# A change to a kernel

A Trainium2 kernel in Tile. Each change is traced through the code before it is run; then its result is given, and at the end why.

## The inputs

From the reference program:

~~~python
D_MODEL = 2048
BATCH = 1
SEQ = 256
DEPTH = 1
CTX_LEN = 256
GRID_W = 64
A_HEADS = 8
A_DK = 128
A_DV = 128
A_WIDTH = A_HEADS * A_DK
B_WIDTH = 1024
CONV_W = 3
D_FF = 5632
CHUNK = 64
EPS = 1e-6
REC_COLS = 4 * A_WIDTH
IN_COLS = REC_COLS + A_WIDTH + 3 * B_WIDTH + 2 * D_MODEL
N_META = 16
BLOCK_Q = 128
SB_HEADS = 8
SB_HEAD_DIM = 128
SB_WIDTH = SB_HEADS * SB_HEAD_DIM
DIFF_HEADS = 8
DIFF_QK_DIM = 64
DIFF_V_DIM = 2 * DIFF_QK_DIM
DIFF_QK_WIDTH = DIFF_HEADS * 2 * DIFF_QK_DIM
DIFF_WIDTH = DIFF_HEADS * DIFF_V_DIM
MIX_WIDTH = SB_WIDTH + DIFF_WIDTH
IN_SIZES = (SB_WIDTH, SB_WIDTH, SB_WIDTH, SB_WIDTH,
            DIFF_QK_WIDTH, DIFF_QK_WIDTH, DIFF_WIDTH, DIFF_WIDTH)
IN_WIDTH = 4 * SB_WIDTH + 2 * DIFF_QK_WIDTH + 2 * DIFF_WIDTH
ROPE_THETA = 500000.0
ROT_DIM = DIFF_QK_DIM // 4
RMS_EPS = 1e-6
SUBLN_EPS = 1e-5
_drawn_inputs = setup_inputs
def setup_inputs(seed=0):
    out = dict(first_inputs(seed))
    for name, value in second_inputs(seed + 1).items():
        if name != "x":
            out[name + "_2"] = value
    return out
def setup_inputs(seed=0):
    import zlib
    import numpy as np
    out = dict(_drawn_inputs(seed))
    spreads = {}
    factors = {'ctx': 8.0,
     'c_ctx': 8.0,
     'norm1_g': 6.082,
     'lb_raw': 8.0,
     'a_norm_g': 8.0,
     'norm2_g': 8.0,
     'ffn_db': 8.0,
     'norm_w_2': 3.953,
     'q_norm_w_2': 8.0,
     'k_norm_w_2': 7.693,
     'lambda_q1_2': 4.045,
     'lambda_k1_2': 2.941,
     'subln_w_2': 8.0}
    for name, (base, spread) in spreads.items():
        noise = np.random.default_rng([zlib.crc32(name.encode()), seed]).standard_normal(out[name].shape)
        drawn = base * np.exp(spread * noise) if base else spread * noise
        out[name] = __import__('jax').numpy.asarray(drawn.astype(out[name].dtype))
    for name, factor in factors.items():
        out[name] = (out[name] * factor).astype(out[name].dtype)
    return out
~~~

## The kernel

This version passes the check below. Parts that the changes do not touch are left out, as marked.

~~~python
import numpy as np
import concourse.bass as bass
import concourse.tile as tile
from concourse import mybir
F32 = mybir.dt.float32
F32R = mybir.dt.float32r
I32 = mybir.dt.int32
AF = mybir.ActivationFunctionType
ALU = mybir.AluOpType
D = 2048
NT = 256
FF = 5632
META = 16
TA = META + NT
# ... lines 15 to 22 left out
def _constants():
# ... lines 24 to 37 left out
    ang = (np.arange(TA, dtype=np.float32)[:, None] * inv[None, :]).astype(np.float32).astype(np.float64)
    cs = np.zeros((128, 2, TA), np.float32)
# ... lines 40 to 45 left out
class Source:
# ... lines 47 to 49 left out
    def at(self, k):
        if self.wait is not None:
# ... lines 52 to 59 left out
class Build:
    def __init__(self, tc, nc, I, out):
        self.tc, self.nc, self.I, self.out = tc, nc, I, out
        self.bg = []
# ... lines 64 to 69 left out
        self.ready = set()
# ... lines 71 to 74 left out
    def t4(self, shape=(128, 4, 256), dt=F32, nm="t4_"):
        return self.p4.tile(list(shape), dt, tag="t4", name=self.nm(nm))
    def t2(self, shape=(128, 512), dt=F32, nm="t2_"):
        return self.p2.tile(list(shape), dt, tag="t2", name=self.nm(nm))
    def s1(self, shape, nm="s1_"):
        return self.ps1.tile(list(shape), F32, tag="s1", name=self.nm(nm))
    def bank(self, shape=(128, 512), nm="ps"):
        return self.pp.tile(list(shape), F32, tag="bank", name=self.nm(nm))
    def pump(self, n=1):
        self.late_due += self.late_rate
        while self.late is not None and self.late_due >= 1.0:
            self.late_due -= 1.0
            if next(self.late, 0) is not None:
                self.late = None
        for _ in range(n):
            while self.bg:
                try:
                    next(self.bg[0])
                    break
                except StopIteration:
                    self.bg.pop(0)
# ... lines 96 to 101 stand in the diff
        for kb in range(0, nkt, n):
            raw = self.pw.tile([128, n, w], F32, tag="raw", bufs=self.n_raw, name=self.nm("raw"))
            d = (queue or nc.sync).dma_start(
                out=raw,
                in_=W[r0 + kb * 128:r0 + (kb + n) * 128, c0:c0 + w].rearrange("(k p) f -> p k f", p=128),
            )
            hi = self.pw.tile([128, n, w], F32R, tag="whi", name=self.nm("whi"))
            lo = self.pw.tile([128, n, w], F32R, tag="wlo", name=self.nm("wlo"))
            with self.tc.high_priority(offset=AHEAD):
                a = nc.scalar.activation(out=hi, in_=raw, func=AF.Copy)
                b = nc.vector.tensor_tensor(out=lo, in0=raw, in1=hi.bitcast(F32), op=ALU.subtract)
            if queue is not None:
                if queue is nc.sync:
                    self.tc.keep_in_program_order(d)
                self.tc.keep_in_program_order(a)
                self.tc.keep_in_program_order(b)
            yield kb, hi, lo
    def gemm_ft(self, W, r0, nkt, c0, srcs, n_pump=1):
        g = self.gemm_steps(W, r0, nkt, c0, srcs)
        regs = next(g)
        for _ in g:
            self.pump(n_pump)
        return regs
    def gemm_steps(self, W, r0, nkt, c0, srcs):
        ntot = sum(s.n for s in srcs)
        banks = [self.bank() for _ in range(4)]
        regs = [b[:, 0:ntot] for b in banks]
        yield regs
        for kt, hi, lo in self.blocks(W, r0, nkt, c0):
            self.products(regs, hi, lo, range(4), kt, kt == 0, kt + 2 == nkt, srcs)
            yield
    def gemm_wide(self, W, r0, nkt, c0, src, take=None, n_pump=1, at_once=2):
        o = None
        for u in range(0, 4, at_once):
            banks = [self.bank((128, 2, 256)) for _ in range(at_once)]
            for kt, hi, lo in self.blocks(W, r0, nkt, c0 + 128 * u, n=8 // at_once):
                for w in (hi, lo):
                    for k in range(8 // at_once):
                        first, last = kt + k == 0, kt + k == nkt - 1
                        for j, b in enumerate(banks):
                            wt = w[:, k, j * 128:(j + 1) * 128]
                            if w is hi:
# ... lines 144 to 146 left out
                self.pump(n_pump)
            if take is None and o is None:
                o = self.t4()
            for j, b in enumerate(banks):
                if take is None:
# ... lines 152 to 155 left out
    def join(self, out, p, q):
        self.nc.scalar.activation(out=out, in_=q, func=AF.Copy)
        self.nc.vector.tensor_tensor(out=out, in0=p, in1=out, op=ALU.add)
    def products(self, regs, hi, lo, js, kt, first, last, srcs):
        for w, k in ((w, k) for w in (hi, lo) for k in range(2)):
            for j in js:
                wt = w[:, k, j * 128:(j + 1) * 128]
                off = 0
                for i, s in enumerate(srcs):
                    o = regs[j][:, off:off + s.n]
                    off += s.n
                    fresh = w is hi and first and k == 0 and i == 0
                    end = w is lo and last and k == 1 and i == len(srcs) - 1
                    self.mat(o, wt, s.hi(kt + k), start=fresh, stop=end)
                    if w is hi:
                        self.mat(o, wt, s.lo(kt + k), start=False, stop=False)
    def gemm_tf(self, W, r0, nkt, c0, srcs, n_pump=1):
        nc = self.nc
        banks = [self.bank() for _ in srcs]
        for kt, hi, lo in self.blocks(W, r0, nkt, c0):
# ... lines 176 to 183 left out
            self.pump(n_pump)
        return banks
    def hl(self, n=256):
        return [self.t4((128, 2, 2, n), F32R) for _ in range(2)]
    def split(self, x, hl, a=0):
        n = x.shape[2]
        for i in range(2):
            v, t = x[:, 2 * i:2 * i + 2, :], hl[i]
            hi, lo = t[:, :, 0, a:a + n], t[:, :, 1, a:a + n]
            self.nc.scalar.activation(out=hi, in_=v, func=AF.Copy)
            self.nc.vector.tensor_tensor(out=lo, in0=v, in1=hi.bitcast(F32), op=ALU.subtract)
    def turned(self, tok, fn):
        for b in range(2):
            ps = self.bank((128, 2, 256))
            for k in range(2):
                for i in range(2):
                    c = (2 * b + k) * 128
                    self.nc.tensor.transpose(ps[:, k, i * 128:(i + 1) * 128], tok(i)[:, c:c + 128], self.ident)
            fn(b, ps)
            yield
    def parts(self, x, t):
        self.nc.scalar.activation(out=t[:, :, 0, :], in_=x, func=AF.Copy)
        self.nc.vector.tensor_tensor(out=t[:, :, 1, :], in0=x, in1=t[:, :, 0, :].bitcast(F32), op=ALU.subtract)
    def halves(self, hls, wait=True):
        r = [self.src(hls, i * 128, i * 128 + 128) for i in range(2)]
        if wait:
            def until(k):
                while hls[k // 4][0].name not in self.ready:
                    self.pump()
            for x in r:
                x.wait = until
        return r
    def row(self, ap, c0, n):
        t = self.t4((128, n))
        self.nc.gpsimd.dma_start(out=t, in_=ap[c0:c0 + n].rearrange("(o c) -> o c", o=1).to_broadcast([128, n]))
# ... lines 219 to 223 left out
    def rsqrt_mean(self, out, sums, n, eps):
        nc = self.nc
        parts = out.shape[0]
        x, t = self.t2((parts, out.shape[1])), self.t2((parts, out.shape[1]))
# ... lines 228 to 233 left out
    def rsqrt_rows(self, sqs, pat, n, eps):
        w = sqs[0].shape[-1]
        parts = 32 * len(sqs)
        ps = self.bank((128, w))
        for j, sq in enumerate(sqs):
            self.mat(ps[32 * j:32 * j + 32, :], pat, sq)
        r = self.t2((parts, w))
        self.rsqrt_mean(r, ps[0:parts, :], n, eps)
        return r
    def spread(self, r, j):
        ps = self.bank((128, r.shape[1]))
        self.mat(ps, self.cst[32 * j:32 * j + 32, C_S1:C_S1 + 128], r[32 * j:32 * j + 32, :])
        return ps
    def copies(self, r, n, parts):
        rb = self.t4((128, n, r.shape[1]))
        s = 128 // parts
        for j in range(n):
            for i in range(parts):
                row = 32 * j + 32 // parts * i
                src = r[row:row + 1, :].rearrange("p (o t) -> p o t", o=1).to_broadcast([1, s, r.shape[1]])
                self.nc.gpsimd.dma_start(out=rb[s * i:s * i + s, j, :], in_=src)
# ... lines 255 to 260 stand in the diff
    def run(self):
        tc = self.tc
        with (
            tc.tile_pool(name="const", bufs=1) as self.pc,
            tc.tile_pool(name="pw", bufs=4) as self.pw,
            tc.tile_pool(name="p4", bufs=28) as self.p4,
            tc.tile_pool(name="p2", bufs=10) as self.p2,
            tc.tile_pool(name="ps1", bufs=12) as self.ps1,
            tc.tile_pool(name="pp", bufs=8, space=bass.MemoryType.PSUM) as self.pp,
        ):
            self.vectors()
            self.norm1()
            self.recurrent()
            self.rest()
            self.ffn()
            self.second()
    def vectors(self):
# ... lines 278 to 285 left out
        self.ident = self.cst[:, C_ID:C_ID + 128]
# ... lines 287 to 297 left out
        def load(items, n, col, queue):
            st = self.s1((128, 128), nm="st")
            nc.gpsimd.memset(st, 0.0)
            for r0, nr, ap, c0, w in items:
                queue.dma_start(out=st[r0:r0 + nr, c0:c0 + w], in_=ap)
            return st, n, col
        def turn(st, n, col):
            ps = self.bank((128, 128))
            nc.tensor.transpose(ps[:, 0:n], st[0:n, :], self.ident[0:n, 0:n])
# ... lines 307 to 312 left out
        sg = self.t2((128, 32), nm="sg")
        nc.scalar.activation(out=sg, in_=v[:, V_C:V_C + 32], func=AF.Sigmoid)
# ... lines 315 to 318 left out
        cstat = self.t2((128, 16, 32), nm="cstat")
# ... lines 320 to 322 left out
        def more_loads():
            q = nc.gpsimd
            st = []
            st.append(load([(0, 16, rows(I["final_g"]), 0, 128), (16, 16, rows(I["norm_w_2"][0]), 0, 128),
# ... lines 327 to 333 left out
            st.append(load([(0, 44, rows(I["ffn_db"][0]), 0, 128)], 44, V_DB, q))
            dw = I["ffn_dw"][0].rearrange("y x (r c) -> (y x r) c", c=128)
            for i in range(4):
                st.append(load([(0, 99, dw[99 * i:99 * i + 99], 0, 128)], 99, V_DW + 99 * i, q))
            return st
        def more(st):
# ... lines 340 to 361 left out
            ps = self.bank((128, 2))
# ... lines 363 to 376 left out
    def mod_cols(self, k0, nk, out):
# ... lines 378 to 381 left out
        acc = [self.bank() for _ in range(2 * w // 512)]
        n = 0
        for c0, r in ((D, acc[0][:, 0:w]), (0, acc[-1][:, 512 - w:512])):
            for kb in range(0, 16, nr):
                raw = self.t4((128, nr, w), nm="em")
                nc.sync.dma_start(
                    out=raw, in_=W[kb * 128:(kb + nr) * 128, c0 + k0 * 128:c0 + k0 * 128 + w].rearrange(
                        "(k p) f -> p k f", p=128)
                )
                for j in range(nr):
                    i = (kb + j) % 4
                    self.mat(r[32 * i:32 * i + 32, :], self.cstat[:, kb + j, :], raw[:, j, :],
                             start=(kb + j < 4 and (len(acc) == 2 or c0 == D)), stop=(kb + j >= 12))
# ... lines 395 to 398 left out
        for a in acc:
            ms = self.t2()
            nc.vector.tensor_copy(ms, a)
            ps = self.bank((128, 4, 128))
            for s in range(4):
                nc.tensor.transpose(ps[:, s, :], ms[:, s * 128:(s + 1) * 128], self.ident)
# ... lines 405 to 420 left out
    def norm1(self):
# ... lines 422 to 432 left out
        self.tc.keep_in_program_order(nc.scalar.preload_act_table_set("natural_log_exp_and_others"))
# ... lines 434 to 445 left out
        def turn(si, g):
            xn[si, g] = self.t4()
            for b in range(2):
                ps = self.bank((128, 2, 256))
                for k in range(2):
                    f = 4 * g + 2 * b + k
                    for i in range(2):
                        nc.tensor.transpose(
                            ps[:, k, i * 128:(i + 1) * 128],
                            tok[si, i, f // 8][:, (f % 8) * 128:(f % 8 + 1) * 128], self.ident,
# ... lines 456 to 458 left out
                else:
                    nc.scalar.activation(out=xn[si, g][:, 2 * b:2 * b + 2, :], in_=ps, func=AF.Copy)
# ... lines 461 to 467 left out
        def prepare(k0, nk):
            ab = []
            yield from self.mod_cols(k0, nk, ab)
# ... lines 471 to 482 left out
        for i, _ in enumerate(prepare(*steps[0])):
            if i == 1:
                for _ in turns(0, 1):
# ... lines 486 to 489 left out
        for step, after in zip(steps, steps[1:] + [None]):
# ... lines 491 to 495 left out
            for c0, c1 in zip(self.early_cols, self.early_cols[1:] + (None,)):
                for j, _ in enumerate(self.early_step(c0, *step, ws)):
                    next(nxt, None)
                    next(more, None)
                    if j == 0 and c1:
                        wn = self.early_weights(c1, *step)
                    elif j == 0 and after:
                        for _ in nxt:
# ... lines 504 to 506 left out
            for _ in more:
                pass
    def early_weights(self, c0, k0, nk):
        queue = self.nc.gpsimd if k0 else self.nc.sync
        return list(self.blocks(self.I["w_in"][0], k0 * 128, nk, c0, queue))
    def early_step(self, c0, k0, nk, ws):
        nc = self.nc
        if k0 == 0:
            self.early[c0] = [self.t4(), self.t4()]
        srcs = [self.act(0), self.act(1)]
        for j in range(4):
            ps = self.bank()
# ... lines 519 to 521 left out
            for si in range(2):
                e = self.early[c0][si][:, j, :]
                o = ps[:, si * 256:(si + 1) * 256]
                if k0 == 0:
                    nc.scalar.activation(out=e, in_=o, func=AF.Copy)
# ... lines 527 to 531 left out
    def late_mod(self):
# ... lines 533 to 541 left out
        def total(b, acc):
            if 4 <= b < 12:
                ps = self.bank((128, 4, 128))
                for s in range(4):
                    nc.tensor.transpose(ps[:, s, :], acc[:, s * 128:(s + 1) * 128], self.ident)
# ... lines 547 to 549 left out
            else:
                if b % 2 == 0:
                    self.gate_rows[b // 8].append(self.row(self.I["b_mod"][0], 2 * D + 512 * b, 1024))
                r = self.gate_rows[b // 8][-1][:, (b % 2) * 512:(b % 2) * 512 + 512]
                ps = self.bank()
# ... lines 555 to 559 left out
        for n, b in enumerate(order):
            acc = self.t2()
# ... lines 562 to 583 left out
    def recurrent(self):
# ... lines 585 to 594 left out
        self.gate_rows = ([], [])
        self.late = self.late_mod()
        for g in range(2):
            sg = {}
            vt = None
            for d in range(2):
                c0 = 1024 + 1024 * d + 512 * g
                if c0 in self.early:
                    for si in range(2):
                        sg[d, si] = self.early[c0][si]
                        nc.scalar.activation(out=sg[d, si], in_=sg[d, si], func=AF.Sigmoid)
                else:
                    regs = self.gemm_ft(W, 0, 16, c0, both, n_pump=4)
                    for si in range(2):
                        sg[d, si] = self.t4()
                        for j in range(4):
# ... lines 611 to 616 stand in the diff
                    for si in range(2):
                        vt[si] = self.t4((128, 2, 512))
                        for i in range(2):
                            b = banks[2 * si + i]
                            if i:
                                nc.vector.tensor_copy(vt[si][:, i, :], b)
                            else:
                                nc.scalar.activation(out=vt[si][:, i, :], in_=b, func=AF.Copy)
                self.bg.append(self.ctx_state(g, d, sg[d, 1], vt[1]))
# ... lines 626 to 631 stand in the diff
        nc = self.nc
        k, lf = self.t2((128, 2, 256)), self.t2((128, 2, 256))
        for i in range(2):
            h = 8 * d + 4 * g + 2 * p + i
            s = sg[:, 2 * p + i, :]
            nc.vector.tensor_scalar(out=k[:, i, :], in0=s, scalar1=self.noml[:, h:h + 1],
                                    scalar2=self.oml[:, h:h + 1], op0=ALU.mult, op1=ALU.add)
            nc.scalar.activation(out=lf[:, i, :], in_=s, func=AF.Ln, scale=self.oml[:, h:h + 1],
                                 bias=self.lb[:, h:h + 1])
        return k, lf
    def ctx_state(self, g, d, sg, vt):
        nc = self.nc
        S = self.t2((128, 4, 128), nm="S")
        self.st[g, d] = S
        for p in range(2):
            kk, lf = self.gates(g, d, p, sg)
            lfp = lf.rearrange("p h t -> p (h t)")
            yield
            C = self.t2()
# ... lines 651 to 653 left out
            dec = self.t2((128, 2, 256))
# ... lines 655 to 662 left out
            else:
                X = self.t2((128, 2, 256))
# ... lines 665 to 672 left out
            ps = self.bank((128, 4, 128))
            for h in range(2):
                for c in range(2):
                    nc.tensor.transpose(ps[:, 2 * h + c, :], dec[:, h, c * 128:(c + 1) * 128], self.ident)
            kd = self.t2((128, 4, 128))
            nc.scalar.activation(out=kd, in_=ps, func=AF.Copy)
            yield
            ps = self.bank((128, 2, 128))
# ... lines 681 to 686 left out
    def hgrn(self, g, q, sf, sb, vt):
        nc = self.nc
        on = self.on[g] = self.t4()
        for p in range(2):
            hp = slice(2 * p, 2 * p + 2)
# ... lines 692 to 700 left out
            C, Cb, X = self.t2(), self.t2(), self.t2()
# ... lines 702 to 707 left out
            def scores(K, Q):
                ps = self.bank((128, 2, 2, 128))
                for h in range(2):
                    for c in range(2):
                        s = slice(h * 256 + c * 128, h * 256 + c * 128 + 128)
# ... lines 713 to 746 left out
            ks = self.t2()
# ... lines 748 to 756 left out
            QF, QB = self.t2(), self.t2()
# ... lines 758 to 786 left out
            ps = self.bank((128, 2, 2, 128))
# ... lines 788 to 790 left out
            nc.scalar.activation(
                out=A.rearrange("p h (c two) t -> p h c two t", two=2)[:, :, :, 1, :], in_=ps, func=AF.Copy
            )
            yield
            po = self.bank((128, 2, 256))
# ... lines 796 to 809 left out
        yield
        yield
        r = self.rsqrt_rows([sq[:, j, :] for j in range(4)], self.ones[:, 0:32], 128, EPS)
        for _ in range(3):
            yield
        for j in range(4):
            ps = self.spread(r, j)
            nc.vector.tensor_tensor(out=on[:, j, :], in0=on[:, j, :], in1=ps, op=ALU.mult)
            yield
    def rest(self):
        nc, v = self.nc, self.vec
        W = self.I["w_in"][0]
        ax = [self.act(0, i * 128, i * 128 + 128) for i in range(2)]
        tt, stt = nc.vector.tensor_tensor, nc.vector.scalar_tensor_tensor
        def product(c0, out=None, func=AF.Copy):
            banks = self.gemm_tf(W, 0, 16, c0, ax)
# ... lines 826 to 831 stand in the diff
                tt(out=o[:, i, :], in0=banks[i], in1=o[:, i, :], op=ALU.mult)
        def conv(g, x, cv):
            u = self.t4((128, 4, 258))
            nc.gpsimd.memset(u[:, :, 0:258:257], 0.0)
            yield
            def fn(b, ps):
                nc.scalar.activation(out=u[:, 2 * b:2 * b + 2, 1:257], in_=ps, func=AF.Copy)
            yield from self.turned(lambda i: x[:, i, :], fn)
            for j in range(4):
                w = [v[:, V_SC + 8 * i + 4 * g + j:V_SC + 8 * i + 4 * g + j + 1] for i in range(3)]
                nc.vector.tensor_scalar(out=cv[:, j, :], in0=u[:, j, 0:256], scalar1=w[0], scalar2=None, op0=ALU.mult)
                for i in (1, 2):
                    stt(out=cv[:, j, :], in0=u[:, j, i:i + 256], scalar=w[i], in1=cv[:, j, :],
                        op0=ALU.mult, op1=ALU.add)
                yield
        def branch(x, cv, y):
# ... lines 848 to 852 left out
            yield from self.turned(lambda i: x[:, i, :], fn)
            self.ready.add(y[0].name)
        yb = []
        for g in range(2):
            x, _ = product(6144 + 512 * g)
            times(self.gemm_tf(W, 0, 16, 7168 + 512 * g, ax), x)
            cv = self.t4()
            self.bg.insert(0, conv(g, x, cv))
            x, _ = product(5120 + 512 * g)
            yb.append(self.hl())
            self.bg.insert(0, branch(x, cv, yb[-1]))
        ayb = self.halves(yb)
        mb = []
        for n in range(4):
            sg, _ = product(10240 + 512 * n, func=AF.Sigmoid)
            times(self.gemm_tf(self.I["w_pb"][0], 0, 8, 512 * n, ayb), sg)
            mb.append(sg)
        self.drain()
        def attn(sg, on, y):
# ... lines 872 to 876 left out
            yield from self.turned(lambda i: sg[:, i, :], fn)
            self.ready.add(y[0].name)
        ya = []
        for g in range(2):
            sg, banks = product(4096 + 512 * g, func=AF.Sigmoid)
            times(banks, sg)
            ya.append(self.hl())
            self.bg.append(attn(sg, self.on[g], ya[-1]))
        aya = self.halves(ya)
        def merge(x, y):
# ... lines 887 to 890 left out
            yield from self.turned(lambda i: x[:, i, :], fn)
            self.ready.add(y[0].name)
        mg = []
        for n in range(4):
            sg, _ = product(8192 + 512 * n, func=AF.Sigmoid)
            times(self.gemm_tf(self.I["w_pa"][0], 0, 8, 512 * n, aya), sg)
            tt(out=sg, in0=sg, in1=mb[n], op=ALU.add)
            mg.append(self.hl())
            self.bg.append(merge(sg, mg[-1]))
        self.x = [[self.load_rows(self.I["x"][0], i, h) for h in range(2)] for i in range(2)]
        amg = self.halves(mg)
        while self.n_mod < 12:
            self.pump()
# ... lines 904 to 907 left out
        for n in range(4):
            banks = self.gemm_tf(self.I["w_o"][0], 0, 16, 512 * n, amg)
            if n == 3:
                self.tc.keep_in_program_order(nc.scalar.preload_act_table_set("natural_log_exp_and_others"))
# ... lines 912 to 920 left out
    def squares(self, x, out):
        self.nc.scalar.activation(out=self.t2(), in_=x, func=AF.Square, accum_out=out)
    def add_rows(self, n, banks, rows):
        nc = self.nc
        r = rows[n // 2][:, (n % 2) * 512:(n % 2) * 512 + 512]
        for i, b in enumerate(banks):
            t, x = self.t2(), self.chunk(i, n)
            nc.vector.tensor_tensor(out=t, in0=b, in1=r, op=ALU.mult)
            nc.vector.tensor_tensor(out=x, in0=x, in1=t, op=ALU.add)
    def ffn(self):
        nc, v = self.nc, self.vec
        stt = nc.vector.scalar_tensor_tensor
        hs = [self.hl() for _ in range(4)]
        def normed():
            for n in range(4):
                xs = self.t4((128, 2, 512))
                for i in range(2):
                    nc.scalar.activation(out=xs[:, i, :], in_=self.chunk(i, n), func=AF.Copy,
# ... lines 939 to 950 left out
                for _ in self.turned(lambda i: xs[:, i, :], fn):
# ... lines 952 to 956 left out
        def wait(k):
            while n_made[0] < min(4, k // 4 + 2):
                next(made, None)
# ... lines 960 to 965 left out
        def conv(n, acc, pads, bb, y):
# ... lines 967 to 971 left out
            for t in taps:
                b = self.t2((128, 4, 64), nm="cb")
# ... lines 974 to 984 left out
            nc.scalar.activation(out=sg, in_=acc, func=AF.Sigmoid)
# ... lines 986 to 991 left out
            self.ready.add(y[0].name)
            yield
        def up(n):
# ... lines 995 to 997 left out
            def take(j, p, q):
                f = 4 * n + j
                pad = self.t2((128, 6, 66), nm="pad")
# ... lines 1001 to 1007 left out
                pads.append(pad)
# ... lines 1009 to 1011 left out
            self.bg.append(conv(n, acc, pads, bb, y))
# ... lines 1013 to 1021 left out
        while self.late is not None:
            self.pump()
# ... lines 1024 to 1028 left out
    def second_start(self, down):
        nc, v = self.nc, self.vec
        self.u = [self.hl(TA) for _ in range(4)]
        self.rr = self.pc.tile([128, TA], F32, name="rr")
        self.bg.append(self.meta())
        fg = [self.row(self.I["final_g"], 1024 * h, 1024) for h in range(2)]
        s1, s2 = self.s1((128, 2, 4)), self.s1((128, 2, 4))
        def turn(n):
            yield
            hf = self.t4()
            def fn(b, ps):
# ... lines 1040 to 1042 left out
                nc.vector.tensor_tensor(out=h, in0=ps, in1=w, op=ALU.mult)
                t = self.u[n][b]
                hi, lo = t[:, :, 0, META:TA], t[:, :, 1, META:TA]
                nc.scalar.activation(out=hi, in_=h, func=AF.Copy)
                nc.vector.tensor_tensor(out=lo, in0=h, in1=hi.bitcast(F32), op=ALU.subtract)
            yield from self.turned(lambda i: self.chunk(i, n), fn)
        def fin(n):
            for i in range(2):
                x = self.chunk(i, n)
                self.squares(x, s1[:, i, n:n + 1])
                nc.vector.tensor_tensor(out=x, in0=x, in1=fg[n // 2][:, (n % 2) * 512:(n % 2) * 512 + 512],
                                        op=ALU.mult)
                self.squares(x, s2[:, i, n:n + 1])
            self.bg.append(turn(n))
        down(fin)
        self.r1 = self.pc.tile([128, 2], F32, name="r1")
# ... lines 1059 to 1064 stand in the diff
            yield
            nc.vector.tensor_reduce(out=t, in_=s2, axis=mybir.AxisListType.X, op=ALU.add)
            nc.vector.tensor_tensor(out=t, in0=t, in1=r1, op=ALU.mult)
            nc.vector.tensor_tensor(out=t, in0=t, in1=r1, op=ALU.mult)
            self.rsqrt_mean(t2, t, D, EPS)
            nc.vector.tensor_tensor(out=t2, in0=t2, in1=r1, op=ALU.mult)
            dg = self.t2((128, 256))
            for i in range(2):
                nc.vector.tensor_scalar(out=dg[:, i * 128:(i + 1) * 128], in0=self.ident, scalar1=t2[:, i:i + 1],
                                        scalar2=None, op0=ALU.mult)
            yield
            yield
            ps = self.bank((128, 256))
            self.mat(ps, self.ones, dg)
            nc.vector.tensor_copy(self.rr[:, META:TA], ps)
            nc.vector.tensor_scalar(out=self.rq, in0=ps, scalar1=1.0 / float(np.sqrt(128.0)), scalar2=None,
                                    op0=ALU.mult)
            yield
        self.bg.append(factors())
    def meta(self):
        nc, v = self.nc, self.vec
        sums = self.s1((128, 2, META))
        for h in range(2):
# ... lines 1088 to 1090 left out
            ps = self.bank((128, 8, META))
            for f in range(8):
                nc.tensor.transpose(ps[:, f, :], t[:, f * 128:(f + 1) * 128], self.ident[0:16, 0:16])
            mt = self.s1((128, 8, META))
            nc.vector.tensor_copy(mt, ps)
            sq = self.s1((128, 8, META))
# ... lines 1097 to 1101 left out
            nc.vector.tensor_tensor(out=mt, in0=mt, in1=w.to_broadcast([128, 8, META]), op=ALU.mult)
# ... lines 1103 to 1105 left out
        pn = self.bank((128, META))
# ... lines 1107 to 1109 left out
        self.rsqrt_mean(self.rr[:, 0:META], pn, D, EPS)
        yield
    def second(self):
        nc, I, v = self.nc, self.I, self.vec
        W = I["w_in_2"][0]
        rx = self.rr[:, META:TA]
        tt, stt = nc.vector.tensor_tensor, nc.vector.scalar_tensor_tensor
        sx = [self.src(self.u, META, TA)]
        sa = [self.src(self.u, 0, TA)]
        self.nones = self.pc.tile([128, 128], F32, name="nones")
        nc.gpsimd.memset(self.nones, -1.0)
        self.rope = self.t4((128, 2, TA))
        nc.scalar.dma_start(out=self.rope.rearrange("p a t -> p (a t)"), in_=I["k_rope"])
        rq = self.rq
        def proj(c0, srcs, n, scale, first=False):
            if n == NT:
                o = self.gemm_wide(W, 0, 16, c0, srcs[0], n_pump=2)
                if first:
                    self.drain()
                b = scale.rearrange("p (o t) -> p o t", o=1).to_broadcast([128, 4, n])
                tt(out=o, in0=o, in1=b, op=ALU.mult)
                return o
            regs = self.gemm_ft(W, 0, 16, c0, srcs, n_pump=2)
            o = self.t4((128, 4, n))
# ... lines 1134 to 1165 stand in the diff
        for s, c0 in ((1, 7168), (0, 3072)):
            for g in range(2):
# ... lines 1168 to 1173 stand in the diff
                if s == 0:
                    nc.vector.tensor_tensor(out=z, in0=z, in1=so[g], op=ALU.mult)
                else:
                    stt(out=z, in0=do[g], scalar=self.sub8, in1=z, op0=ALU.mult, op1=ALU.mult)
                mixed.append(self.hl())
                self.split(z, mixed[-1])
        self.drain()
        mixed = mixed[2:] + mixed[:2]
        toks = [self.src(mixed, i * 128, i * 128 + 128) for i in range(2)]
        for n in range(4):
            banks = self.gemm_tf(I["w_out_2"][0], 0, 16, 512 * n, toks)
            for i in range(2):
# ... lines 1186 to 1194 stand in the diff
            nc.gpsimd.affine_select(out=b, in_=b, pattern=[[0, 2], [1, 128]], compare_op=ALU.is_ge, fill=0.0,
                                    base=-1, channel_multiplier=-1)
        zm = self.bank((128, NT))
        for j in range(4):
            self.mat(zm[32 * j:32 * j + 32, :], k[:, j, 0:32], q[:, j, :], start=True, stop=False)
        vm4 = self.t2((128, 128))
# ... lines 1201 to 1206 stand in the diff
        av = []
        for p in range(2):
            heads = (2 * p, 2 * p + 1)
            zx = [self.bank((128, 384)) for _ in heads]
            for i, j in enumerate(heads):
                qh, kh = q[:, j, :], k[:, j, :]
                self.mat(zx[i][:, 0:256], kh[:, META:META + 128], qh, start=True, stop=False)
                self.mat(zx[i][:, 256:384], kh[:, META + 128:TA], qh[:, 128:256], start=False, stop=False)
            yield
            ab, sp = self.t4((128, 2, 384)), self.t4((128, 2, 384))
            for i in range(2):
                nc.scalar.activation(out=ab[:, i, :], in_=zx[i], func=AF.Abs)
            nc.scalar.activation(out=ab, in_=ab, func=AF.Exp, scale=-1.0)
            yield
            nc.scalar.activation(out=ab, in_=ab, func=AF.Ln, bias=self.eps_ap(1.0, 128))
            for i in range(2):
                nc.vector.scalar_tensor_tensor(out=sp[:, i, :], in0=zx[i], scalar=0.0, in1=ab[:, i, :],
                                               op0=ALU.max, op1=ALU.add)
                strict(sp[:, i, :])
# ... lines 1226 to 1232 stand in the diff
                m = slice(32 * j, 32 * j + 32)
                self.mat(zx[i][:, 0:256], tri, s[:, 0:256], start=False, stop=False)
                self.mat(zx[i][:, 128:256], self.nones, s[:, 256:384], start=False, stop=False)
                self.mat(zx[i][:, 256:384], tri, s[:, 256:384], start=False, stop=True)
            for i, j in enumerate(heads):
                s = sp[:, i, :]
                m = slice(32 * j, 32 * j + 32)
                k16 = slice(32 * j, 32 * j + META)
                self.mat(zm[m, :], tri[k16, m], spm[k16, :], start=False, stop=False)
                self.mat(zm[m, :], self.nones[:, 0:32], s[:, 0:256], start=False, stop=False)
                self.mat(zm[m, 128:256], self.nones[:, 0:32], s[:, 256:384], start=False, stop=True)
            yield
            a = self.t4((128, 2, 384))
            av.append(a)
            for i in range(2):
                nc.scalar.activation(out=a[:, i, :], in_=zx[i], func=AF.Exp)
                strict(a[:, i, :])
            yield
        for j in range(4):
            m = slice(32 * j, 32 * j + META)
            nc.scalar.activation(out=am[m, :], in_=zm[m, :], func=AF.Exp)
        yield
        for p in range(2):
            a = av[p]
            for i in range(2):
                j = 2 * p + i
                o = self.bank((128, NT))
                c = slice(j * 128, (j + 1) * 128)
                m = slice(32 * j, 32 * j + META)
                self.mat(o, vx[:, 0, c], a[:, i, 0:256], start=True, stop=False)
                self.mat(o[:, 128:256], vx[:, 1, c], a[:, i, 256:384], start=False, stop=False)
                self.mat(o, vm4[m, :], am[m, :], start=False, stop=True)
                nc.scalar.activation(out=so[:, j, :], in_=o, func=AF.Copy)
            yield
    def qk_norm(self, x, wcol, t0):
        nc = self.nc
        n = x.shape[2]
        w = self.vec[:, wcol:wcol + 1]
        sq = self.t4((128, 4, n))
        nc.scalar.activation(out=sq, in_=x, func=AF.Square)
        yield
        yield
        r = self.rsqrt_rows([sq[:, j, :] for j in range(4)], self.cst[:, C_BD:C_BD + 32], 64, EPS)
        for _ in range(5):
            yield
        rot = self.t4((128, 4, n))
        nc.gpsimd.memset(rot, 0.0)
        rb = self.copies(r, 4, 2)
        for _ in range(8):
            yield
        for i in range(2):
            h = slice(2 * i, 2 * i + 2)
            self.pin(nc.vector.scalar_tensor_tensor(out=x[:, h, :], in0=x[:, h, :], scalar=w, in1=rb[:, h, :],
                                                    op0=ALU.mult, op1=ALU.mult))
            yield
        for b in (0, 64):
            nc.gpsimd.dma_start(out=rot[b:b + 8], in_=x[b + 8:b + 16])
            nc.gpsimd.dma_start(out=rot[b + 8:b + 16], in_=x[b:b + 8])
        for _ in range(3):
            yield
        for i in range(2):
            h = slice(2 * i, 2 * i + 2)
            def tab(a):
                return self.rope[:, a:a + 1, t0:t0 + n].to_broadcast([128, 2, n])
            self.pin(nc.vector.tensor_tensor(out=rot[:, h, :], in0=rot[:, h, :], in1=tab(1), op=ALU.mult))
            nc.gpsimd.tensor_tensor(out=x[:, h, :], in0=x[:, h, :], in1=tab(0), op=ALU.mult)
            yield
        yield
        for i in range(2):
            h = slice(2 * i, 2 * i + 2)
            self.pin(nc.vector.tensor_tensor(out=x[:, h, :], in0=x[:, h, :], in1=rot[:, h, :], op=ALU.add))
# ... lines 1304 to 1313 stand in the diff
            for c, r in enumerate(half):
                self.mat(pc[c][:, 0:N0], q[r, j, 0:128], k[r, j, 0:N0], start=True, stop=False)
            for c, r in enumerate(half):
                self.mat(pc[c][:, N0:N0 + N1], q[r, j, 128:256], k[r, j, :], start=False, stop=True)
            for c, ps in enumerate(pc):
                nc.scalar.activation(out=s[:, c, :], in_=ps, func=AF.Copy)
                for a in (META, N0 + N0):
                    b = s[:, c, a:a + 128]
# ... lines 1322 to 1329 stand in the diff
            yield
            for i in range(2):
                for c in range(2):
                    nc.scalar.activation(out=s[:, c, cut[i]], in_=s[:, c, cut[i]], func=AF.Exp, scale=scale,
                                         bias=mx[:, i, c:c + 1], accum_out=sm[:, i, c:c + 1])
            nc.vector.reciprocal(out=sm, in_=sm)
            nc.vector.tensor_scalar(out=sm[:, :, 1], in0=sm[:, :, 1], scalar1=self.lam, scalar2=-1.0,
                                    op0=ALU.mult, op1=ALU.mult)
            yield
            for i in range(2):
                nc.vector.tensor_scalar(out=s[:, 0, cut[i]], in0=s[:, 0, cut[i]], scalar1=sm[:, i, 0:1], scalar2=None,
# ... lines 1341 to 1347 stand in the diff
            for i, a in enumerate((META, N0 + META, N0 + N0)):
                nc.tensor.transpose(px[:, i * 128:(i + 1) * 128], w[:, a:a + 128], self.ident)
            for i, a in enumerate((0, N0)):
                nc.tensor.transpose(pm[:, i * 128:(i + 1) * 128], w[:, a:a + META], self.ident)
            wx, wm = self.t2((128, 384)), self.t2((META, NT))
# ... lines 1353 to 1358 stand in the diff
            self.mat(o[:, 128:256], vx[:, 1, c], wx[:, 256:384], start=False, stop=False)
# ... lines 1360 to 1365 stand in the diff
        yield
        r = self.rsqrt_rows([sq[:, j, :] for j in range(4)], self.ones[:, 0:32], 128, 1e-5)
        for _ in range(6):
            yield
        rb = self.copies(r, 4, 1)
        for _ in range(8):
            yield
        for i in range(2):
            h = slice(2 * i, 2 * i + 2)
            self.pin(nc.vector.tensor_tensor(out=do[:, h, :], in0=do[:, h, :], in1=rb[:, h, :], op=ALU.mult))
            yield
_INS = [
    "x", "c", "ctx", "c_ctx", "w_mod", "b_mod", "norm1_g", "w_in", "lb_raw", "a_norm_g", "sconv_w", "w_pa", "w_pb",
    "w_o", "norm2_g", "w_up", "ffn_dw", "ffn_db", "w_down", "final_g", "meta_2", "norm_w_2", "w_in_2", "q_norm_w_2",
    "k_norm_w_2", "lambda_q1_2", "lambda_k1_2", "lambda_q2_2", "lambda_k2_2", "subln_w_2", "w_out_2",
]
def kernel(**inputs):
    import concourse.bacc as bacc
    from concourse.bass_utils import run_bass_kernel_spmd
    nc = bacc.Bacc("TRN2", target_bir_lowering=False, num_devices=1)
    arrays, aps = {}, {}
    consts = _constants()
    for name in _INS + list(consts):
        a = consts[name] if name in consts else np.ascontiguousarray(inputs[name])
        arrays[f"in_{name}"] = a
        aps[name] = nc.dram_tensor(f"in_{name}", a.shape, mybir.dt.from_np(a.dtype), kind="ExternalInput").ap()
    out = nc.dram_tensor("out_0", (NT, D), F32, kind="ExternalOutput").ap()
    with tile.TileContext(nc) as tc:
        Build(tc, nc, aps, out).run()
    r = run_bass_kernel_spmd(nc, [arrays], core_ids=[0])
    return np.asarray(r.results[0]["out_0"]).reshape(1, NT, D)
~~~

## The check

Each version is built for the chip and then run in the instruction-level simulator with its race detector on. The run must end, and the outputs must be finite and agree with the reference within bounds. A version can fail by a data race, a semaphore race, a deadlock, NaN or inf, wrong values, a read of memory that it has not written, or a refusal by the build. The simulator fills memory that was never written with NaN and refuses most reads of bytes that still belong to an earlier tile. Tile gives a tile its slot at its first write; tiles of one tag take their slots in the order in which the code first writes them, while other ready work may be reordered; a deadlock over slots is found when the kernel is built.

## Change 1, to the kernel above

~~~diff
--- before.py
+++ after.py
@@ -96,6 +96,18 @@
     def drain(self):
         while self.bg:
             self.pump()
+    def staggered(self, gens, apart):
+        live, todo, n = [], list(gens), 0
+        while live or todo:
+            if todo and n % apart == 0:
+                live.append(todo.pop(0))
+            for g in list(live):
+                try:
+                    next(g)
+                except StopIteration:
+                    live.remove(g)
+            n += 1
+            yield
     def blocks(self, W, r0, nkt, c0, queue=None, n=2):
         nc = self.nc
         w = 1024 // n
@@ -255,6 +267,8 @@
         return rb
     def pin(self, ins):
         return self.tc.keep_in_program_order(ins)
+    def exp_ln(self):
+        self.pin(self.nc.scalar.preload_act_table_set("natural_log_exp_and_others"))
     def eps_ap(self, eps, parts):
         i = {1e-6: 0, 1e-5: 1, 1.0: 2}[eps]
         return self.eps[0:parts, i:i + 1]
@@ -611,6 +625,7 @@
                             nc.scalar.activation(
                                 out=sg[d, si][:, j, :], in_=regs[j][:, si * 256:(si + 1) * 256], func=AF.Sigmoid
                             )
+                self.exp_ln()
                 if d == 0:
                     banks = self.gemm_tf(W, 0, 16, 3072 + 512 * g, toks, n_pump=4)
                     vt = {}
@@ -626,6 +641,7 @@
             q = self.gemm_wide(W, 0, 16, 512 * g, ax, n_pump=2)
             sq = self.t4()
             nc.scalar.activation(out=sq, in_=q, func=AF.Sigmoid)
+            self.exp_ln()
             nc.vector.tensor_tensor(out=q, in0=q, in1=sq, op=ALU.mult)
             self.bg.append(self.hgrn(g, q, sg[0, 0], sg[1, 0], vt[0]))
     def gates(self, g, d, p, sg):
@@ -826,6 +842,8 @@
             out = self.t4((128, 2, 512))
             for i in range(2):
                 nc.scalar.activation(out=out[:, i, :], in_=banks[i], func=func)
+            if func is AF.Sigmoid and self.bg:
+                self.exp_ln()
             return out, banks
         def times(banks, o):
             for i in range(2):
@@ -1059,6 +1077,7 @@
         self.rq = self.pc.tile([128, NT], F32, name="rq")
         def factors():
             r1 = self.r1
+            self.exp_ln()
             t, t2 = self.s1((128, 2)), self.s1((128, 2))
             nc.vector.tensor_reduce(out=t, in_=s1, axis=mybir.AxisListType.X, op=ALU.add)
             self.rsqrt_mean(r1, t, D, EPS)
@@ -1134,32 +1153,19 @@
             for j in range(4):
                 tt(out=o[:, j, :], in0=regs[j], in1=scale, op=ALU.mult)
             return o
-        def values(c0):
-            o = proj(c0, sa, TA, self.rr)
-            vx, vm = self.t4((128, 2, 512)), self.t2((META, 512))
-            for i in range(3):
-                ps = self.bank()
-                a, e = (0, META) if i == 2 else (META + 128 * i, META + 128 * i + 128)
-                for j in range(4):
-                    nc.tensor.transpose(ps[0:e - a, j * 128:(j + 1) * 128], o[:, j, a:e], self.ident)
-                if i == 2:
-                    nc.scalar.activation(out=vm, in_=ps[0:META, :], func=AF.Copy)
-                else:
-                    nc.scalar.activation(out=vx[:, i, :], in_=ps, func=AF.Copy)
-            return vx, vm
         so, do = {}, {}
         for g in range(2):
             q = proj(4096 + 512 * g, sx, NT, rx, g == 0)
             self.bg.append(self.qk_norm(q, V_QN, META))
             k = proj(5120 + 512 * g, sa, TA, self.rr)
             self.bg.append(self.qk_norm(k, V_KN, 0))
-            vv = values(6144 + 512 * g)
+            vv = proj(6144 + 512 * g, sa, TA, self.rr)
             do[g] = self.t4()
             self.bg.append(self.diff(g, q, k, vv, do[g]))
         for g in range(2):
             q = proj(512 * g, sx, NT, rq)
             k = proj(1024 + 512 * g, sa, TA, self.rr)
-            vv = values(2048 + 512 * g)
+            vv = proj(2048 + 512 * g, sa, TA, self.rr)
             so[g] = self.t4()
             self.bg.append(self.stick(g, q, k, vv, so[g]))
         mixed = []
@@ -1168,6 +1174,8 @@
                 z = proj(c0 + 512 * g, sx, NT, rx)
                 sg = self.t4()
                 nc.scalar.activation(out=sg, in_=z, func=AF.Sigmoid)
+                if self.bg:
+                    self.exp_ln()
                 if s == 0 and g == 1:
                     self.drain()
                 nc.vector.tensor_tensor(out=z, in0=z, in1=sg, op=ALU.mult)
@@ -1186,9 +1194,25 @@
                 ot = self.t2()
                 stt(out=ot, in0=self.chunk(i, n), scalar=self.r1[:, i:i + 1], in1=banks[i], op0=ALU.mult, op1=ALU.add)
                 nc.sync.dma_start(out=self.out[i * 128:(i + 1) * 128, n * 512:(n + 1) * 512], in_=ot)
+    def values(self, o):
+        nc = self.nc
+        vx, vm = self.t4((128, 2, 512)), self.t2((META, 512))
+        yield
+        yield
+        for i in range(3):
+            ps = self.bank()
+            a, e = (0, META) if i == 2 else (META + 128 * i, META + 128 * i + 128)
+            for j in range(4):
+                nc.tensor.transpose(ps[0:e - a, j * 128:(j + 1) * 128], o[:, j, a:e], self.ident)
+            if i == 2:
+                nc.scalar.activation(out=vm, in_=ps[0:META, :], func=AF.Copy)
+            else:
+                nc.scalar.activation(out=vx[:, i, :], in_=ps, func=AF.Copy)
+            yield
+        return vx, vm
     def stick(self, g, q, k, vv, so):
         nc = self.nc
-        vx, vm = vv
+        vx, vm = yield from self.values(vv)
         tri = self.cst[:, C_TRI:C_TRI + 128]
         def strict(x):
             b = x.rearrange("p (a t) -> p a t", t=128)[:, 0:3:2, :]
@@ -1201,6 +1225,7 @@
         for j in range(4):
             nc.gpsimd.dma_start(out=vm4[32 * j:32 * j + META, :], in_=vm[:, j * 128:(j + 1) * 128])
         yield
+        yield
         am, spm = self.t2((128, NT)), self.t2((128, NT))
         nc.scalar.activation(out=am, in_=zm, func=AF.Abs)
         nc.scalar.activation(out=am, in_=am, func=AF.Exp, scale=-1.0)
@@ -1226,7 +1251,7 @@
             if p == 0:
                 nc.scalar.activation(out=am, in_=am, func=AF.Ln, bias=self.eps_ap(1.0, 128))
                 nc.vector.scalar_tensor_tensor(out=spm, in0=zm, scalar=0.0, in1=am, op0=ALU.max, op1=ALU.add)
-            for _ in range(4):
+            for _ in range(6):
                 yield
             for i, j in enumerate(heads):
                 s = sp[:, i, :]
@@ -1304,10 +1329,11 @@
             yield
     def diff(self, g, q, k, vv, do):
         nc = self.nc
-        vx, vm = vv
+        vx, vm = yield from self.values(vv)
         N0, N1 = META + 128, TA
         scale = 1.0 / 8.0
-        for j in range(4):
+        cut = (slice(0, N0), slice(N0, N0 + N1))
+        def head(j):
             s = self.t4((128, 2, N0 + N1))
             pc = [self.bank((128, N0 + N1)) for _ in range(2)]
             half = [slice(64 * c, 64 * c + 64) for c in range(2)]
@@ -1322,8 +1348,8 @@
                     nc.gpsimd.affine_select(out=b, in_=b, pattern=[[-1, 128]], compare_op=ALU.is_ge, fill=-1e30,
                                             base=0, channel_multiplier=1)
             yield
+            yield
             mx, sm = self.s1((128, 2, 2)), self.s1((128, 2, 2))
-            cut = (slice(0, N0), slice(N0, N0 + N1))
             for i in range(2):
                 nc.vector.tensor_reduce(out=mx[:, i, :], in_=s[:, :, cut[i]], axis=mybir.AxisListType.X, op=ALU.max)
             nc.vector.tensor_scalar(out=mx, in0=mx, scalar1=-scale, scalar2=None, op0=ALU.mult)
@@ -1341,7 +1367,7 @@
                                         op0=ALU.mult)
                 nc.vector.scalar_tensor_tensor(out=s[:, 0, cut[i]], in0=s[:, 1, cut[i]], scalar=sm[:, i, 1:2],
                                                in1=s[:, 0, cut[i]], op0=ALU.mult, op1=ALU.add)
-            for _ in range(2):
+            for _ in range(4):
                 yield
             px, pm = self.bank((128, 384)), self.bank((META, NT))
             w = s[:, 0, :]
@@ -1353,6 +1379,7 @@
             nc.scalar.activation(out=wx, in_=px, func=AF.Copy)
             nc.scalar.activation(out=wm, in_=pm, func=AF.Copy)
             yield
+            yield
             o = self.bank((128, NT))
             c = slice(j * 128, (j + 1) * 128)
             self.mat(o, vx[:, 0, c], wx[:, 0:256], start=True, stop=False)
@@ -1360,6 +1387,7 @@
             self.mat(o, vm[:, c], wm, start=False, stop=True)
             nc.scalar.activation(out=do[:, j, :], in_=o, func=AF.Copy)
             yield
+        yield from self.staggered([head(j) for j in range(4)], 5)
         sq = self.t4()
         nc.scalar.activation(out=sq, in_=do, func=AF.Square)
         yield
~~~

### Trace

**Step 1. The hunks in order.**
- `staggered`: new generator that interleaves several generators, starting one every `apart` rounds.
- `exp_ln`: a pinned table preload on ScalarE. Calls are added in `recurrent` (two places), `product`, `factors` and the z loop.
- `values`: leaves `second`, becomes a generator method, and runs inside `stick` and `diff`. It touches `vx` (tag t4), `vm` (t2) and three banks. `vv` is now the raw projection, shape (128, 4, 272).
- z loop: `if self.bg: self.exp_ln()`.
- `stick`: `yield from self.values(vv)`, one more yield after the `vm4` DMAs, and `range(4)` becomes `range(6)` in the p loop.
- `diff`: the body becomes `head(j)`, `cut` is hoisted, yields are added (one, two, one), and `staggered(..., 5)` drives four heads.

**Step 2. Table preloads.** An ACTIVATE whose function is missing from the active set gives garbage, but the Trainium skill's ScalarE page says a compiler pass places a load before each activation that needs one. The preload names a set holding exp and ln and writes no tile. A following Sigmoid gets its own load. Data is untouched.

**Step 3. `values` operands.** `o` is (128, 4, 272). For i=0 the slice is 16:144, for i=1 144:272, for i=2 0:16. Each transpose writes `ps[0:128 or 0:16, j*128:(j+1)*128]`, four times 512 B, so exactly one 2 KiB bank. `vx[:, i, :]` is written for i=0,1 and `vm` for i=2, before `return vx, vm`. Both consumers start using them after the `yield from`. The shapes match the later reads `vx[:, 1, c]` and `vm[:, c]`.

**Step 4. `head(j)` closures.** `j` is a parameter, and `s`, `pc`, `mx`, `sm`, `px`, `wx`, `o` are locals of each generator. `cut` is defined before the heads run. No late binding mixes the heads.

**Step 5. `staggered` by hand.** A head has 2 yields after the scores, 1 after the max, 1 after the reciprocal, 4, 2 and 1: 11 yields, hence 12 `next` calls.
- n=0 starts head 0, n=5 head 1, n=10 head 2, n=15 head 3.
- Head 0 ends at n=11, so three heads are live at n=10 and 11.
- Head 3 ends at n=26. The generator yields for n=0..26, 27 times.

Bank pressure: `pc` is read in the same segment that writes it, `px`/`pm` likewise, and `o` likewise. No head holds a bank across a yield. The extra overlap costs one `s` slot of 3328 B for one more head in t4. Whether the 28 slots run short depends on the live set, checked in step 9.

**Step 6. Does emission order still put every write ahead of its read?** The background queue is pumped by count, and only `if s == 0 and g == 1: self.drain()` empties it near the end. The pumps need counting.
- `gemm_wide`: u = 0, 2; each has blocks with n=4, so 4 trips; 8 calls of `pump(2)` = 16 pumps.
- `gemm_ft`: `blocks` with n=2 gives 8 trips, 8 calls of `pump(2)` = 16 pumps.

Every `proj` therefore gives 16 pumps. After the first, `if first: self.drain()` empties the queue. Call that moment T=0; `qk_norm(q)` is appended there.

Appends: k norm T=16, diff0 T=32, q1 norm 48, k1 norm 64, diff1 80, stick0 at 128 (three projections later), stick1 at 176. z projections end at 192 (s=1,g=0), 208 (s=1,g=1), 224 (s=0,g=0), 240 (s=0,g=1).

`pump` on StopIteration pops and goes on to the next generator in the same pump, so a generator costs exactly its number of yields.

**Step 7. Yields per generator.**
- `qk_norm`: 2+5+8+2+3+2+1+2 = 25.
- `diff` before: 4×7 = 28, then 2+6+8+2 = 18, total 46. After: 5 (`values`) + 27 + 18 = 50.
- `stick` before: 1 + 2×(1+1+4+1+1) + 1 + 2 = 20. After: 5 + 2 + 2×(1+1+6+1+1) + 1 + 2 = 30.

Before the change: 25, 50, diff0 ends 96, 121, 146, diff1 ends 192, stick0 ends 212, stick1 ends 232. The read of `do[1]` at 208 and of `so[0]` at 224 both come after the writes, which agrees with the passing version.

After the change: 25, 50, diff0 ends 100, 125, 150, diff1 ends 200, stick0 ends 230, stick1 ends 260. The queue is never empty in between, since each append precedes its turn.

**Step 8. Deadlines.**
- `do[0]`, read at T=192, complete at 100. Fine.
- `do[1]`, read at T=208, complete at 200. Eight pumps spare.
- `so[0]`, read by `nc.vector.tensor_tensor(out=z, in0=z, in1=so[g], op=ALU.mult)` with s=0, g=0 at T=224. Stick0 began after 200, so 24 of its `next` calls have run. Its only writes are `nc.scalar.activation(out=so[:, j, :], in_=o, func=AF.Copy)`, which sit behind 5+2+20+1 = 28 yields: heads 0 and 1 in call 29, heads 2 and 3 in call 30, that is T=229 and 230.

Could something pump between 208 and 224 beyond the 16? `split` and `hl` do not pump, and `exp_ln` does not. `drain()` is guarded by `g == 1`. `self.late` is already None after `while self.late is not None` in `ffn`, and it would not advance `bg` anyway.

So the multiply is traced while `so[0]` has no write at all. Tile tracks dependencies from accesses already traced, so there is no producer for that read to wait on. The tile has not even been given a slot, which happens at its first write.

`so[1]` is read after the drain and is sound.

**Step 9. t4 slots.** Held through this phase: 4 for x and 8 for `u`, plus `rope` up to the last `qk_norm`, `do`, `so`, the queued q/k/vv and the temporaries. During diff1's heads (about T=155 to 182): 12, `do` 2, q1,k1 2, vx 1, `s` up to 2, q,k,vv of both stick groups 6, about 25 with a new `z` beyond. This is tight; the exact figure turns on which projection lands beside three live heads. At n=10,11 of diff1, T≈166, stick1's q and k exist but its vv is only being computed, so about 25. No certain overflow follows.

**Step 10. Weighing.** The slot pressure is possible but not shown. The early read of `so[0]` is fixed by Python trace order and holds on every schedule, missing its deadline by 6 pumps. The forecast is a read of a tile that is not yet written, caught in the simulator.

Verdict before the run: it reads memory that it has not written, or goes out of bounds (chance of passing: 6 in 100).

### Result

The version read memory that it had not written, or went out of bounds.

~~~text
RuntimeError: Attempt to read data for sbuf tensor t4_3101_18596 (id: 2648) accessed memory that's potentially conflicting with
  - t4_2994_17824 (line 76, 
~~~

## Trying a fix

Steps 6 to 8 already locate the fault. The message's read of `t4_3101_18596` is likely their early read of `so[0]`, with `t4_2994_17824` likely the older tile on those bytes. Line 76 is `t4`'s allocation; the message is cut there. `stick0` must be traced to its end before the multiply.

~~~diff
--- before.py
+++ after.py
@@ -1177,6 +1177,7 @@
                 if self.bg:
                     self.exp_ln()
-                if s == 0 and g == 1:
-                    self.drain()
+                if s == 0:
+                    while len(self.bg) > 1 - g:
+                        self.pump()
                 nc.vector.tensor_tensor(out=z, in0=z, in1=sg, op=ALU.mult)
                 if s == 0:
~~~

At 224 the queue holds both sticks. Seven pumps finish `stick0` at 230 and take `stick1` one segment in, so all of `so[0]` is traced before its read; g == 1 still empties the queue. `do[1]` keeps its eight pumps. A recount of t4 gives about 26 or 27 live tiles at worst, within 28, and no stick runs beside another. The remaining risk is a slot or ordering fault that the first one hid. Chance of passing: 86 in 100.

The patched version passed the check.

The pass confirms the diagnosis and the ordering; the version was not run on a chip. The patch cures the fault: `stick` for g=0 is always traced to its end before the multiply. It gives up spreading seven pumps over the next projection, and keeps the rest of the change. The reads of `do` still rest on pump counts, with eight spare for `do[1]`; a ready test there would mend that. The tile total in the forecast rests partly on left-out lines.

## Why change 1 failed

Rule, from the check's terms and Tile's dependency tracking: of a tile's writes, Tile by itself makes a read wait only on those already traced, and a tile gets its slot at its first write. Before the change the shorter generators protected the multiply, since the last write to `so[0]` was traced by pump 212. On a chip the multiply would likewise have no wait on those writes and would take foreign bytes; this is inferred from the code, not run.

The trace in hindsight. Steps 6 to 8 decided it, and their counts hold, as do the old totals of 46 and 20. Step 5's list of moments with three live heads (n=10 and 11) is incomplete, since heads 1, 2 and 3 also overlap at n=15 and 16. Its "`s` slot of 3328 B" is wrong as a slot size: 3328 B per partition is the size of the `s` tile, while a slot of tag t4 is sized to the largest tile of the tag and so takes at least the 4352 B of a (128, 4, 272) tile. The number of slots does not change. Step 9's slot doubt was left open; it rests partly on left-out lines (`load_rows`, `chunk`) for the 4 x tiles. The patched version keeps the same staggering in `diff` and builds and runs, so slots do not run out there. Step 2's table preloads and step 8's eight spare pumps for `do[1]` stay in it as well. The trace named no second fault, and the run showed none.

To carry over. When a change adds yields or moves work into generators advanced by counted pumps, recount for each main-line read whether the generator's last write is traced before it, and look for a drain or a ready test that guarantees it for every loop index.
